# A change to a kernel

A Trainium2 kernel in raw Bass. Each change is traced through the code before it is run; then its result is given, and at the end why.

## The inputs

From the reference program:

~~~python
D_MODEL = 1024
BATCH = 1
SEQ = 512
DEPTH = 2
CHUNK = 64
D_MIX = D_MODEL
D_CONV = D_MIX // 2
D_POOL = D_MIX - D_CONV
CONV_HEADS = 8
CONV_WIDTH = 31
POOL_WINDOWS = (2, 4, 8, 16)
N_POOL_GROUPS = len(POOL_WINDOWS)
POOL_GROUP = D_POOL // N_POOL_GROUPS
D_IN = 2 * D_CONV + D_POOL
PEER_HEADS = 8
N_KEYS = 128
N_EXPERTS = N_KEYS * N_KEYS
D_KEY = 256
D_HALF = D_KEY // 2
PEER_TOPK = 16
PEER_BLOCK = 128
EPS = 1e-6
kernel_name = "hybrid_conv_pool_peer_encoder"
_drawn_inputs = setup_inputs
def setup_inputs(seed: int = 0) -> dict:
    key = jax.random.key(seed)
    ks = jax.random.split(key, 24)
    f32 = jnp.float32
    D = D_MODEL
    def nrm(k, shape, scale):
        return jax.random.normal(k, shape, f32) * scale
    return {
        "x": nrm(ks[0], (BATCH, SEQ, D), 1.0),
        "c": nrm(ks[1], (BATCH, D), 1.0),
        "w_ada": nrm(ks[2], (DEPTH, D, 6 * D), 0.5 * D ** -0.5),
        "b_ada": nrm(ks[3], (DEPTH, 6 * D), 0.02),
        "norm1_g": 1.0 + nrm(ks[4], (DEPTH, D), 0.05),
        "norm2_g": 1.0 + nrm(ks[5], (DEPTH, D), 0.05),
        "w_in": nrm(ks[6], (DEPTH, D, D_IN), D ** -0.5),
        "w_out": nrm(ks[7], (DEPTH, D_MIX, D), D_MIX ** -0.5),
        "conv_w": nrm(ks[8], (DEPTH, CONV_WIDTH, D_CONV), CONV_WIDTH ** -0.5),
        "conv_b": nrm(ks[9], (DEPTH, D_CONV), 0.02),
        "conv_ln_g": 1.0 + nrm(ks[10], (DEPTH, D_CONV), 0.05),
        "conv_ln_b": nrm(ks[11], (DEPTH, D_CONV), 0.02),
        "pool_w": nrm(ks[12], (DEPTH, N_POOL_GROUPS, POOL_GROUP, POOL_GROUP), POOL_GROUP ** -0.5),
        "pool_b": nrm(ks[13], (DEPTH, N_POOL_GROUPS, POOL_GROUP), 0.02),
        "pool_scale": 1.0 + nrm(ks[14], (DEPTH, D_POOL), 0.1),
        "peer_wq": nrm(ks[15], (DEPTH, D, PEER_HEADS * D_KEY), D ** -0.5),
        "peer_keys": nrm(ks[16], (DEPTH, PEER_HEADS, 2, N_KEYS, D_HALF), D_HALF ** -0.5),
        "peer_u": nrm(ks[17], (DEPTH, N_EXPERTS, D), D ** -0.5),
        "peer_v": nrm(ks[18], (DEPTH, N_EXPERTS, D), (PEER_HEADS * PEER_TOPK) ** -0.5),
        "final_g": 1.0 + nrm(ks[19], (D,), 0.05),
    }
def setup_inputs(seed=0):
    import zlib
    import numpy as np
    out = dict(_drawn_inputs(seed))
    spreads = {}
    factors = {'norm1_g': 3.355,
     'norm2_g': 8.0,
     'conv_b': 8.0,
     'conv_ln_g': 5.498,
     'conv_ln_b': 8.0,
     'pool_b': 8.0,
     'peer_wq': 2.858,
     'peer_keys': 2.828,
     'peer_u': 3.158,
     'peer_v': 2.842}
    for name, (base, spread) in spreads.items():
        noise = np.random.default_rng([zlib.crc32(name.encode()), seed]).standard_normal(out[name].shape)
        drawn = base * np.exp(spread * noise) if base else spread * noise
        out[name] = __import__('jax').numpy.asarray(drawn.astype(out[name].dtype))
    for name, factor in factors.items():
        out[name] = (out[name] * factor).astype(out[name].dtype)
    return out
~~~

## The kernel

This version passes the check below. Parts that the changes do not touch are left out, as marked.

~~~python
from contextlib import ExitStack
import concourse.bass as bass
from concourse import mybir
ALU = mybir.AluOpType
ACT = mybir.ActivationFunctionType
AX_X = mybir.AxisListType.X
F32 = mybir.dt.float32
F32R = mybir.dt.float32r
F16 = mybir.dt.float16
U32 = mybir.dt.uint32
I32 = mybir.dt.int32
P = 128
LOWEST = -3.4028234e38
GATE_UP = 16384.0
COL_NORM1, COL_NORM2, COL_BADA = 0, 8, 16
COL_CONVB, COL_LNG, COL_LNB, COL_POOLB, COL_POOLS, COL_CONVW = 64, 68, 72, 76, 80, 84
def hybrid_encoder(nc, x_in, c_in, ada_t, win_t, wout_t, wq_t, u_t, v_t, keys_in, poolw_in, small_in,
                   finalg_in, ident_in, out):
    DEPTH, N_ADA = ada_t.shape[0], ada_t.shape[1]
    D = ada_t.shape[3]
    KC = D // P
    LAST = DEPTH - 1
    T = x_in.shape[2]
    N_WIN, N_WOUT, N_WQ, N_U, N_V = (w.shape[1] for w in (win_t, wout_t, wq_t, u_t, v_t))
    CONV = N_WIN // 3
    TAPS = 31
    WINDOWS = (2, 4, 8, 16)
    HEADS, TOPK = N_WQ // 2, 16
    SEGS = 2 * HEADS
    TT = T // P
    EPS = 1e-6
    RING = 4
# ... lines 33 to 42 left out
    for name, n in (("win", N_WIN), ("wout", N_WOUT), ("wq", N_WQ), ("u", N_U), ("v", N_V)):
        assert n % RING == 0
# ... lines 45 to 47 left out
    ROUNDS = CHUNKS // RING
    NEXT_SLOTS = 8
    NEXT_FROM = 3
    NEXT_ROUNDS = (N_ADA - NEXT_SLOTS) // RING
    ADA_FIRST = 2 * KC
# ... lines 53 to 72 stand in the diff
    g_dram = nc.dram_tensor("g_scratch", [GBLOCKS, P, N_U, GTOK], F32, kind="Internal").ap()
    ctx = ExitStack()
    with ctx:
        def sb(name, shape, dt=F32):
            return ctx.enter_context(nc.sbuf_tensor(name, shape, dt))
        def sem(name):
            return ctx.enter_context(nc.semaphore(name))
        x = sb("x", [P, KC, T])
        h = sb("h", [P, KC, T])
        h_hi = sb("h_hi", [P, KC, T], F32R)
        h_lo = sb("h_lo", [P, KC, T], F32R)
        ring = sb("ring", [P, RING, KC * P])
        w_hi = sb("w_hi", [P, 2, KC * P], F32R)
        w_lo = sb("w_lo", [P, 2, KC * P], F32R)
        v_hi = sb("v_hi", [P, 2, T], F32R)
        v_lo = sb("v_lo", [P, 2, T], F32R)
        norm_tmp = sb("norm_tmp", [P, 4, T])
        scratch = sb("scratch", [P, 32 * T])
        u_pad = sb("u_pad", [P, CONV, UPAD + T])
        z_pad = sb("z_pad", [P, CONV, ZPAD + T])
        keys = sb("keys", [P, SEGS * P])
        small = sb("small", [P, COL_CONVW + CONV * TAPS])
        ones = sb("ones", [P, P])
        ident = sb("ident", [P, P])
        iota_b = sb("iota_b", [P, P], F16)
        iota_f = sb("iota_f", [P, 16])
        inv_count = sb("inv_count", [P, 16])
        cond = sb("cond", [P, D])
        finalg = sb("finalg", [P, KC])
# ... lines 102 to 108 stand in the diff
            return scratch[:, at * T:(at + n) * T]
        mix = part(0, 8).rearrange("p (c t) -> p c t", t=T)
        sq = part(8, 8).rearrange("p (c t) -> p c t", t=T)
        conv_y = part(16, 4).rearrange("p (c t) -> p c t", t=T)
        pooled = part(20, 4).rearrange("p (c t) -> p c t", t=T)
        psum_a = part(24, 3)[:, 0:2 * (ZPAD + T)].rearrange("p (c t) -> p c t", t=ZPAD + T)
        conv_odd = part(27, 1)
        diag = norm_tmp[:, 0, :].rearrange("p (a t) -> p a t", t=P)
        sig = part(28, 2).rearrange("p (c t) -> p c t", t=T)
        poolw = part(30, 1).rearrange("p (g d) -> p g d", d=P)
        iota_i = part(31, 1)[:, 0:P].bitcast(I32)
        def tap(i):
            return part(8 + i // TT, 1)[:, i % TT * P:(i % TT + 1) * P] if i < TAPS else \
                part(31, 1)[:, (i - TAPS) * P:(i - TAPS + 1) * P]
        ada = part(16, 8).rearrange("p (s c) -> p s c", c=D)
        q_t = part(0, 16).rearrange("p (n t) -> p n t", t=T)
# ... lines 125 to 144 stand in the diff
        best = rest[:, 768:896].rearrange("p (s k) -> p s k", k=TOPK)
        bj = rest[:, 896:1024].bitcast(U32)
        ja_u = rest[:, 1024:1152].bitcast(U32)
        jb_u = rest[:, 1152:1280].bitcast(U32)
        ja_f = rest[:, 1280:1408].rearrange("p (s k) -> p s k", k=TOPK)
        jb_f = rest[:, 1408:1536].rearrange("p (s k) -> p s k", k=TOPK)
        gsum = rest[:, 1536:1536 + TT * HEADS]
        ginv = rest[:, 1600:1600 + TT * HEADS]
        big = u_pad[:, :, :].rearrange("p c t -> p (c t)")[:, 0:SEGS * P]
        big2 = z_pad[:, :, :].rearrange("p c t -> p (c t)")[:, 0:SEGS * P]
        def later(n):
            s = n % LATER_SLOTS
            if EARLY_LATER <= n < 3 * KC:
                return hf[:, s * D:(s + 1) * D]
            return part((0 if n < EARLY_LATER else 16) + 2 * s, 2)
        hb = hf.bitcast(F16)
        hot2 = hb[:, 0:2 * TOK * P].rearrange("p (b j i) -> p b j i", b=2, j=TOK)
        hot1 = hb[:, 2 * TOK * P:6 * TOK * P].rearrange("p (b j q i) -> p b j q i", b=2, j=TOK, q=2)
        bank = ctx.enter_context(nc.psum_tensor("bank", [P, 8, 512], F32))
# ... lines 164 to 170 left out
        diag_ready, spread, down_done = sem("diag_ready"), sem("spread"), sem("down_done")
        scaled, h_ready = sem("scaled"), sem("h_ready")
        dve_step, act_step, pool_step = sem("dve_step"), sem("act_step"), sem("pool_step")
# ... lines 174 to 194 left out
        ga_landed = [sem(f"ga_landed{s}") for s in range(RING)]
        g_landed = [sem(f"g_landed{s}") for s in range(2)]
        w_step, v_high, w_ready = sem("w_step"), sem("v_high"), sem("w_ready")
        own_ready, own_spread = sem("own_ready"), sem("own_spread")
# ... lines 199 to 205 stand in the diff
            eng.wait_ge(tile_landed[n % RING], 16 * ROUNDS * l + 16 * first + 16 * (n // RING) + 16)
        def wait_hi(eng, l, first, n):
            eng.wait_ge(split_hi, CHUNKS * l + RING * first + (n + 1))
        def wait_lo(eng, l, first, n):
# ... lines 210 to 216 left out
        def _(sp):
            sp.dma_start(x[:, :, :], x_in).then_inc(x_landed, 16)
            sp.dma_start(cond[:, :], c_in.to_broadcast([P, D])).then_inc(cond_landed, 16)
            sp.dma_start(finalg[:, :], finalg_in).then_inc(const_landed, 16)
            sp.dma_start(ident[:, :], ident_in).then_inc(const_landed, 16)
            with sp.Fori(0, ADA_FIRST // RING) as r:
                for s in range(RING):
                    sp.wait_ge(ada_used[s], r + 1)
                    sp.dma_start(ada[:, s, :], ada_t[0, RING * r + s]).then_inc(ada_landed[s], 16)
            def load_tile(l, src, i, first, n):
                sp.wait_ge(tile_used[n % RING], ROUNDS * l + first + (n // RING + 1))
                sp.dma_start(ring[:, n % RING, :], src[l, i]).then_inc(tile_landed[n % RING], 16)
            def load_later(n):
                sp.wait_ge(later_used[n % LATER_SLOTS], n // LATER_SLOTS + 1)
                sp.dma_start(later(n), ada_t[0, ADA_FIRST + n]).then_inc(later_landed[n % LATER_SLOTS], 16)
            with sp.Fori(0, DEPTH) as l:
# ... lines 233 to 241 left out
                with sp.If(l < 1):
                    sp.wait_ge(lo_ready_h, KC)
# ... lines 244 to 262 left out
                def load_next(turn, s):
                    sp.wait_ge(next_used[s], N_ADA // NEXT_SLOTS * l + turn + 1)
                    sp.dma_start(ada_next[:, s, :], ada_t[(l + 1) % DEPTH, NEXT_SLOTS * turn + s]).then_inc(next_landed[s], 16)
# ... lines 266 to 268 left out
                def up_rounds(start, end):
                    with sp.Fori(start, end) as r:
                        up_round(r)
                up_rounds(0, 1)
                with sp.If(l < LAST):
                    sp.wait_ge(score_ready, 4 * TT * l + 4 * TT)
                    for s in range(NEXT_SLOTS):
                        load_next(0 * l, s)
                    settle(sp)
                    up_rounds(1, NEXT_FROM)
                    with sp.Fori(0, NEXT_ROUNDS // 2) as q:
                        for half in range(2):
                            for s in range(RING):
                                load_next(q + 1, RING * half + s)
                            up_round(2 * q + (NEXT_FROM + half))
                with sp.Else():
                    up_rounds(1, NEXT_FROM + NEXT_ROUNDS)
                up_rounds(NEXT_FROM + NEXT_ROUNDS, N_U // RING)
                def load_back(first, n):
                    c, slot = RING * first + n, n % RING
                    sp.wait_ge(w_ready, N_V * l + RING * first + (n + 1))
                    if n % 2:
# ... lines 291 to 297 stand in the diff
                for s in range(RING):
                    sp.wait_ge(ga_stored[s], 16 * (N_U // RING) * l + 16 * (N_U // RING - 2) + 16)
                for n in range(RING):
                    load_back(0, n)
                for s in range(1, RING):
                    load_tile(l, v_t, s, 0, stages["v"] + s)
                for s in range(RING):
                    sp.wait_ge(ga_stored[s], 16 * (N_U // RING) * l + 16 * (N_U // RING) + 16)
                settle(sp)
                with sp.Fori(0, N_V // RING - 1) as r:
# ... lines 308 to 310 left out
            for k in range(KC):
                sp.wait_ge(out_ready, k + 1)
                sp.dma_start(out[:, k, :], h[:, k, :]).then_inc(out_stored, 16)
            sp.wait_ge(out_stored, 16 * KC)
        @block.tensor
        def _(pe):
# ... lines 317 to 322 left out
            def sums(of, n, k, last):
                return pe.matmul(bank[:, 0, :], ones[:, :], of[:, k, :], start=(n == 0), stop=(n == last))
            def sum_square(n_norm, k):
                pe.wait_ge(squared, KC * n_norm + (k + 1))
                mm = sums(sq, k, k, KC - 1)
                if k == KC - 1:
                    mm.then_inc(summed, 1)
# ... lines 330 to 332 left out
            def first_two(l, stage, order, h_base):
# ... lines 334 to 344 left out
                for n in range(2):
                    for i, k in enumerate(order):
                        if n == 0:
                            pe.wait_ge(lo_ready_h, 3 * KC * l + h_base + (i + 1))
                        mm = pe.matmul(bank[:, 2 + n, :], w_hi[:, n, k * P:(k + 1) * P], h_lo[:, k, :],
                                       start=False, stop=(i == KC - 1))
                    mm.then_inc(chunk_done, 1)
# ... lines 352 to 361 left out
            def other_half(l):
# ... lines 363 to 373 left out
                for n in range(2):
                    for k in range(CONV):
                        if n == 0:
                            pe.wait_ge(lo_ready_h, 3 * KC * l + KC + CONV + (k + 1))
                        mm = pe.matmul(bank[:, 2 + n, :], w_hi[:, n, k * P:(k + 1) * P], h_lo[:, k, :],
                                       start=False, stop=(k == CONV - 1))
                    mm.then_inc(chunk_done, 1)
            def product(l, first, n, to):
# ... lines 382 to 388 left out
                for k in range(KC):
                    mm = pe.matmul(to, w_lo[:, b, k * P:(k + 1) * P], h_hi[:, k, :], start=False, stop=(k == KC - 1))
                mm.then_inc(chunk_done, 1)
            for k in range(KC):
                sum_square(0, k)
            with pe.Fori(0, DEPTH) as l:
# ... lines 395 to 403 left out
                for k in range(TAPS):
                    mm = pe.matmul(bank[:, 1, :], tap(k), u_pad[:, CONV - 1, k:k + T], start=(k == 0), stop=(k == TAPS - 1))
                mm.then_inc(conv_last, 1)
# ... lines 407 to 410 left out
                for i in range(SHARED):
                    k = TAPS - SHARED + i
                    mm = pe.matmul(bank[:, 2, :], tap(TAPS + i), u_pad[:, CONV - 2, k:k + T],
                                   start=(i == 0), stop=(i == SHARED - 1))
                mm.then_inc(conv_part, 1)
                for n, j in enumerate([0, 1, CONV - 1, CONV - 2]):
# ... lines 417 to 420 left out
                    mm = sums(conv_y, n, j, CONV - 1)
                mm.then_inc(ln_summed, 1)
                pool_half(l, 0)
                pe.wait_ge(centered, CONV * l + CONV)
                for j in range(CONV):
                    pe.wait_ge(ln_squared, CONV * l + (j + 1))
                    mm = sums(sq, j, j, CONV - 1)
                mm.then_inc(ln_summed, 1)
# ... lines 429 to 447 left out
                for a in range(TT):
                    if a >= 2:
                        pe.wait_ge(score_ready, 4 * TT * l + 4 * (a - 1))
                    for s in range(SEGS):
                        mm = pe.matmul(bank[:, 4 * (a % 2) + s // 4, (s % 4) * P:(s % 4 + 1) * P],
                                       q_t[:, s, a * P:(a + 1) * P], keys_v[:, s, :], start=True, stop=True)
                        if s % 4 == 3:
                            mm.then_inc(score_product, 1)
# ... lines 456 to 464 left out
                for n, src in enumerate((i1_f, i2_f, gate)):
                    for a in range(TT):
                        mm = pe.transpose(bank[:, 2 + n, a * P:(a + 1) * P], src[:, a, :], ident[:, :])
                mm.then_inc(turned, 1)
                for s in range(RING):
                    up_chunk(RETRIEVING // RING + 1, s)
                with pe.Fori(0, LATE // RING) as r:
                    for s in range(RING):
                        up_chunk(r + EARLY // RING, s)
                        b = s % 2
                        pe.wait_ge(hot_ready, LATE * l + RING * r + s + 1)
                        pe.wait_ge(gate_copied, LATE * l + RING * r + s + 1)
                        for j in range(TOK):
                            to = bank[:, 2 + 2 * b + j // PER_BANK, (j % PER_BANK) * P:(j % PER_BANK + 1) * P]
                            for q in range(2):
                                mm = pe.matmul(to, hot2[:, b, j, :], hot1[:, b, j, q, :], start=(q == 0), stop=(q == 1))
                        mm.then_inc(gate_product, 1)
                with pe.Fori((EARLY + LATE) // RING, N_U // RING) as r:
                    for s in range(RING):
                        up_chunk(r, s)
                def down_chunk(r, s, first=False):
                    b = s % 2
                    wait_hi(pe, l, r, stages["v"] + s)
                    pe.wait_ge(w_ready, N_V * l + RING * r + (s + 1 + RING))
                    for k in list(range(2, KC)) + [0, 1]:
                        if first and k == 0:
                            pe.wait_ge(gelu_done, N_U * l + N_U + 2)
                        for part_w in (v_hi, v_lo):
                            pe.matmul(bank[:, k, 0:TD], w_hi[:, b, k * P:(k + 1) * P], part_w[:, b, 0:TD],
                                      start=(first and part_w is v_hi), stop=False)
                    wait_lo(pe, l, r, stages["v"] + s)
                    for k in range(KC):
                        mm = pe.matmul(bank[:, k, 0:TD], w_lo[:, b, k * P:(k + 1) * P], v_hi[:, b, 0:TD],
                                       start=False, stop=False)
                    mm.then_inc(chunk_done, 1)
                pe.wait_ge(gate_copied, LATE * l + LATE + 2)
                for s in range(RING):
                    down_chunk(0, s, first=(s == 0))
                with pe.Fori(1, N_V // RING - 1) as r:
                    for s in range(RING):
                        down_chunk(r, s)
                for s in range(RING - 1):
                    down_chunk(N_V // RING - 1, s)
                r, s = N_V // RING - 1, RING - 1
                b = s % 2
# ... lines 510 to 522 stand in the diff
                for k in range(KC - SUM_LAG, KC):
                    sum_square(2 * l + 2, k)
            spread_roots(ROOTS * DEPTH)
        @block.scalar
        def _(act):
            def copy(to, of):
                return act.activation(to, of, ACT.Copy)
# ... lines 530 to 545 left out
            with act.Fori(0, DEPTH) as l:
                def hi(first, n):
                    wait_landed(act, l, first, n)
                    wait_product(act, l, first, n - 2)
                    copy(w_hi[:, n % 2, :], ring[:, n % RING, :]).then_inc(split_hi, 1)
# ... lines 551 to 567 left out
                for n in range(N_WIN):
# ... lines 569 to 574 left out
                    if n >= 2 * CONV:
                        copy(z_pad[:, n - 2 * CONV, ZPAD:], bank[:, 2 + n % 6, :]).then_inc(z_ready, 1)
                    hi(0, n + 2)
                    for i in range(PE_TAPS * n // (N_WIN - 1), min(PE_TAPS * (n + 1) // (N_WIN - 1), PE_TAPS)):
                        j, k = (CONV - 1, i) if i < TAPS else (CONV - 2, i - SHARED)
                        at = COL_CONVW + j * TAPS + k
                        act.activation(tap(i), ident[:, :], ACT.Copy, scale=small[:, at:at + 1]).then_inc(taps_made, 1)
# ... lines 582 to 584 left out
                for g in range(CONV):
                    act.wait_ge(mix_b_ready, CONV * l + (g + 1))
                    copy(h_hi[:, CONV + g, :], mix[:, CONV + g, :]).then_inc(hi_ready_h, 1)
# ... lines 588 to 591 left out
                def split_mix(j):
                    act.wait_ge(mix_a_ready, CONV * l + (j + 1))
                    copy(h_hi[:, j, :], mix[:, j, :]).then_inc(hi_ready_h, 1)
# ... lines 595 to 611 left out
                for n in range(N_WQ):
                    hi(0, stages["wq"] + n + 2)
                    copy(q_t[:, n, :], bank[:, 2 + n % 6, :]).then_inc(q_ready, 1)
                for s in range(LATER_SLOTS):
                    act.wait_ge(later_used[s], LATER // LATER_SLOTS + 1)
                for a in range(TT):
                    for b in range(4):
                        act.wait_ge(score_product, 4 * TT * l + (4 * a + b + 1))
                        copy(scores[:, a, 4 * b:4 * b + 4, :],
                             bank[:, 4 * (a % 2) + b, :].rearrange("p (s k) -> p s k", k=P)).then_inc(score_ready, 1)
                def gelu(r, s):
# ... lines 623 to 625 left out
                    act.dma_start(ga_dram[RING * r + s], norm_tmp[:, s, :]).then_inc(ga_stored[s], 16)
                act.preload_act_table(ACT.Gelu)
                with act.Fori(0, RETRIEVING // RING) as r:
# ... lines 629 to 632 left out
                act.activation(gate[:, :, :], gate[:, :, :], ACT.Exp).then_inc(exp_done, 1)
                act.preload_act_table(ACT.Gelu)
                for r in range(RETRIEVING // RING, EARLY // RING):
                    for s in range(RING):
# ... lines 637 to 645 stand in the diff
                        r = 2 * GCH // RING * pair + (EARLY + GCH * b + n) // RING
                        s = (GCH * b + n) % RING
                        hi(r, stages["u"] + s + 2)
                        gelu(r, s)
                        act.wait_ge(gate_product, LATE * l + 2 * GCH * pair + (GCH * b + n + 3))
                        if n == 0:
                            act.wait_ge(g_stored[b], 16 * G_OF[b] * l + 16 * pair + 16)
                        for half in range(TOK // PER_BANK):
                            t0 = n * TOK + half * PER_BANK
                            ins = act.activation(g_out[:, b, :, t0:t0 + PER_BANK],
                                                 bank[:, 2 + 2 * (s % 2) + half, :].rearrange("p (t i) -> p i t", i=P),
                                                 ACT.Copy, scale=1.0 / GATE_UP)
                        ins.then_inc(gate_copied, 1)
                    act.wait_ge(gate_copied, LATE * l + 2 * GCH * pair + (GCH * b + GCH + 2))
                    act.dma_start(g_dram[2 * pair + b], g_out[:, b, :, :]).then_inc(g_stored[b], 16)
                with act.Fori(0, GBLOCKS // 2) as pair:
                    for b in range(2):
                        gate_block(pair, b)
                gate_block(GBLOCKS // 2, 0)
                with act.Fori((EARLY + LATE) // RING, N_U // RING - 1) as r:
                    for s in range(RING):
                        hi(r, stages["u"] + s + 2)
                        gelu(r, s)
                def split_v(r, n):
# ... lines 670 to 680 stand in the diff
                    with act.Fori(start, end) as r:
                        for s in range(RING):
                            split_v(r, s + 2)
                            hi(r, stages["v"] + s + 2)
                high_rounds(0, N_V // RING - 1)
                for s in range(RING - 2):
                    split_v(N_V // RING - 1, s + 2)
                    hi(N_V // RING - 1, stages["v"] + s + 2)
# ... lines 689 to 692 left out
        def _(pool):
# ... lines 694 to 696 left out
            pool.tensor_copy(iota_f[:, :], iota_i[:, 0:16]).then_inc(pool_step, 1)
            pool.tensor_copy(iota_b[:, :], iota_i).then_inc(consts_made, 1)
            pool.memset(row_base[:, :], 0.0).then_inc(consts_made, 1)
            pool.wait_ge(consts_made, 3)
# ... lines 701 to 706 stand in the diff
                pool.memset(z_pad[:, :, 0:ZPAD], 0.0)
                pool.memset(psum_a[:, :, 0:ZPAD], 0.0).then_inc(pads_zeroed, 1)
                pool.wait_ge(pads_zeroed, l + 1)
                def lo(first, n):
                    wait_hi(pool, l, first, n)
                    pool.tensor_tensor(w_lo[:, n % 2, :], ring[:, n % RING, :], w_hi[:, n % 2, :].bitcast(F32),
                                       ALU.subtract).then_inc(tile_used[n % RING], 1)
                for n in range(OWN_LOW, N_WIN + RING):
                    lo(0, n)
# ... lines 716 to 736 stand in the diff
            steps = [0]
            POOL_STEPS = sum(w.bit_length() - 1 + 2 for w in WINDOWS)
            STEPS = 3 * 5 + 4 + (CONV - 1) * TAPS - SHARED + 1 + POOL_STEPS + TT * (5 * (SEGS + HEADS) + 12) + 14
            for s in range(RING):
# ... lines 741 to 745 left out
            dve.nop().then_inc(w_ready, RING)
            dve.nop().then_inc(rows_used, ROWS)
            dve.wait_ge(consts_made, 4)
            dve.tensor_scalar(inv_count[:, :], iota_f[:, :], 1.0, None, ALU.add).then_inc(dve_step, 1)
            dve.wait_ge(dve_step, 1)
# ... lines 751 to 761 stand in the diff
                                         accum_out=mod_sum[:, ADA_FIRST + n:ADA_FIRST + n + 1])\
                   .then_inc(later_used[n % LATER_SLOTS], 1)
            def wait_later(n):
                for s in range(LATER_SLOTS):
                    dve.wait_ge(later_used[s], n // LATER_SLOTS + 1)
            def modulate(s, m):
                dve.scalar_tensor_tensor(ada[:, s, :], ada[:, s, :], 1.0, cond[:, :], ALU.mult, ALU.mult,
                                         accum_out=mod_sum[:, bass.ds(m, 1)]).then_inc(ada_used[s], 1)
# ... lines 770 to 776 left out
            def count(ins):
                steps[0] += 1
                ins.then_inc(dve_step, 1)
            def rstd(l, n_root, width):
                v, r0, r, t = (norm_tmp[:, 1, n * TT:(n + 1) * TT] for n in range(4))
                def link(ins):
                    count(ins)
                    dve.wait_ge(dve_step, STEPS * l + (FIRST + steps[0]))
                for a in range(TT):
                    cols = slice(a * P, (a + 1) * P)
                    ins = dve.scalar_tensor_tensor(norm_tmp[:, 2, cols], bank[:, 0, cols], 1.0 / width, ident[:, :],
                                                   ALU.mult, ALU.mult, accum_out=t[:, a:a + 1])
                link(ins)
                dve.tensor_scalar(v, t, EPS, None, ALU.add).then_inc(var_ready, 1)
# ... lines 791 to 795 left out
                dve.tensor_tensor(diag, ident[:, :].unsqueeze(1).to_broadcast([P, TT, P]),
                                  r.unsqueeze(2).to_broadcast([P, TT, P]), ALU.mult).then_inc(diag_ready, 1)
# ... lines 798 to 808 left out
            with dve.Fori(0, DEPTH) as l:
                def link(ins):
                    count(ins)
                    dve.wait_ge(dve_step, STEPS * l + (FIRST + steps[0]))
                def lo_h(n_norm, n, col):
                    for k in range(KC):
                        dve.wait_ge(hi_ready_h, 3 * KC * l + (n + k + 1))
                        dve.scalar_tensor_tensor(h_lo[:, k, :], h[:, k, :], mod[:, col + k:col + k + 1],
                                                 h_hi[:, k, :].bitcast(F32), ALU.add, ALU.subtract).then_inc(lo_ready_h, 1)
# ... lines 818 to 829 left out
                def gains(which, col, gain):
                    dve.scalar_tensor_tensor(coef[:, which, :], mod[:, col:col + KC], 1.0, small[:, gain:gain + KC],
                                             ALU.add, ALU.mult).then_inc(coef_ready, 1)
# ... lines 833 to 835 left out
                def lo(n):
                    wait_hi(dve, l, 0, n)
                    dve.tensor_tensor(w_lo[:, n % 2, :], ring[:, n % RING, :], w_hi[:, n % 2, :].bitcast(F32),
                                      ALU.subtract).then_inc(tile_used[n % RING], 1)
# ... lines 840 to 859 left out
                def pool_mix():
                    for g in range(CONV):
                        dve.wait_ge(pool_product, CONV * l + (g + 1))
                        dve.tensor_scalar(mix[:, CONV + g, :], bank[:, 4 + g, :], small[:, COL_POOLB + g:COL_POOLB + g + 1],
                                          small[:, COL_POOLS + g:COL_POOLS + g + 1], ALU.add, ALU.mult).then_inc(mix_b_ready, 1)
# ... lines 865 to 868 left out
                def conv(j, n_taps):
                    dve.wait_ge(u_ready, CONV * l + (j + 1))
                    for k in range(n_taps):
# ... lines 872 to 874 left out
                        if k >= 2:
                            dve.wait_ge(dve_step, STEPS * l + (FIRST + steps[0] - 1))
# ... lines 877 to 888 left out
                    dve.wait_ge(dve_step, STEPS * l + (FIRST + steps[0]))
# ... lines 890 to 918 left out
                for j in range(CONV):
                    dve.scalar_tensor_tensor(conv_y[:, j, :], bank[:, 0, :], -1.0 / (CONV * P), conv_y[:, j, :],
                                             ALU.mult, ALU.add).then_inc(centered, 1)
# ... lines 922 to 926 left out
                for j in range(CONV):
                    dve.tensor_tensor(conv_y[:, j, :], conv_y[:, j, :], r, ALU.mult).then_inc(normed, 1)
# ... lines 929 to 933 left out
                for n in range(N_WOUT):
                    wait_product(dve, l, 0, stages["wout"] + n)
                    dve.scalar_tensor_tensor(x[:, n, :], bank[:, 2 + n % 6, :], mod[:, 2 * KC + n:2 * KC + n + 1],
                                             x[:, n, :], ALU.mult, ALU.add).then_inc(x_new, 1)
# ... lines 938 to 953 left out
                def every(n, make):
                    for s in range(n):
                        count(make(s))
                    dve.wait_ge(dve_step, STEPS * l + (FIRST + steps[0]))
# ... lines 958 to 973 left out
                def next_modulation(n):
                    settle(dve)
                    with dve.If(l < LAST):
                        for m in range(nexts[0], nexts[0] + n):
                            slot, turn = m % NEXT_SLOTS, m // NEXT_SLOTS
                            dve.wait_ge(next_landed[slot], 16 * (N_ADA // NEXT_SLOTS) * l + 16 * turn + 16)
                            dve.scalar_tensor_tensor(ada_next[:, slot, :], ada_next[:, slot, :], 1.0, cond[:, :],
                                                     ALU.mult, ALU.mult, accum_out=mod_sum[:, m:m + 1])\
                               .then_inc(next_used[slot], 1)
                    nexts[0] += n
                for a in range(TT):
# ... lines 985 to 997 left out
                    count(dve.tensor_scalar(ja_u, bj, 4, None, ALU.logical_shift_right))
                    link(dve.tensor_scalar(jb_u, bj, TOPK - 1, None, ALU.bitwise_and))
                    count(dve.tensor_copy(idx_f[:, :, :], idx_u[:, :, :]))
                    count(dve.tensor_copy(ja_f.rearrange("p s k -> p (s k)"), ja_u))
                    link(dve.tensor_copy(jb_f.rearrange("p s k -> p (s k)"), jb_u))
                    for half, (jf, to) in enumerate(((ja_f, i1_f), (jb_f, i2_f))):
                        link(dve.tensor_tensor(eq_4, jf.unsqueeze(3).to_broadcast(shape4),
                                               iota_f[:, :].unsqueeze(1).unsqueeze(1).to_broadcast(shape4), ALU.is_equal))
                        link(dve.tensor_tensor(eq_4, eq_4, i2[:, :, half, :].unsqueeze(2).to_broadcast(shape4), ALU.mult))
                        link(dve.tensor_reduce(to[:, a, :].rearrange("p (h k) -> p h k", k=TOPK), eq_4, AX_X, ALU.add))
                        next_modulation(3 if a < TT - 1 else 2)
                    dve.tensor_tensor(gate[:, a, :].rearrange("p (h k) -> p h k", k=TOPK), best[:, :, :],
                                      best[:, :, 0:1].to_broadcast([P, HEADS, TOPK]), ALU.subtract).then_inc(retrieved, 1)
                    dve.wait_ge(retrieved, TT * l + (a + 1))
                assert nexts[0] == N_ADA, nexts
                dve.wait_ge(exp_done, l + 1)
                gate_v = gate.rearrange("p a (h k) -> p (a h) k", k=TOPK)
                link(dve.tensor_reduce(gsum, gate_v, AX_X, ALU.add))
                link(dve.reciprocal(ginv, gsum))
                dve.tensor_tensor(gate_v, gate_v, ginv.unsqueeze(2).to_broadcast([P, TT * HEADS, TOPK]), ALU.mult)\
                   .then_inc(gate_ready, 1)
                row_f, cell_f = rest[:, 512:512 + PICKS], rest[:, 768:768 + PICKS]
                link(dve.scalar_tensor_tensor(row_f, i1_f[:, TT - 1, :], float(P), i2_f[:, TT - 1, :], ALU.mult, ALU.add))
                count(dve.tensor_scalar(cell_f, row_f, float(T), own_token[:, 0:1], ALU.mult, ALU.add))
                link(dve.tensor_scalar(row_f, row_f, row_base[:, 0:1], None, ALU.add))
                count(dve.tensor_copy(picked[0].bitcast(U32), row_f))
                count(dve.tensor_copy(picked[1].bitcast(U32), cell_f))
                count(dve.tensor_scalar(row_base[:, :], row_base[:, :], float(N_U * P), None, ALU.add))
                dve.wait_ge(gate_ready, l + 1)
# ... lines 1027 to 1038 stand in the diff
                        b = s % 2
                        wait_hi(dve, l, r + (stages["u"] + EARLY) // RING, s)
                        dve.tensor_tensor(w_lo[:, b, :], ring[:, s, :], w_hi[:, b, :].bitcast(F32), ALU.subtract)\
                           .then_inc(tile_used[s], 1)
                        dve.wait_ge(gate_product, LATE * l + RING * r + (s + 1))
                        for j in range(TOK):
                            t = RING * TOK * r + (s * TOK + j)
                            col = bass.ds(t, 1)
                            dve.tensor_scalar(hot2[:, b, j, :], iota_b[:, :], i2_t[:, col], None, ALU.is_equal)
                            for q, g_part in enumerate((ghi_t, glo_t)):
# ... lines 1049 to 1066 stand in the diff
                        wait_hi(dve, l, r + stages["u"] // RING, s)
                        dve.tensor_tensor(w_lo[:, s % 2, :], ring[:, s, :], w_hi[:, s % 2, :].bitcast(F32), ALU.subtract)\
# ... lines 1069 to 1075 stand in the diff
                    ga = ga_in[:, s % RING, :].rearrange("p (b t) -> p b t", t=GTOK)
                    dve.tensor_tensor(ga, ga, g_in[:, s // 2 % 2, :, s % 2 * GTOK:(s % 2 + 1) * GTOK], ALU.mult)\
                       .then_inc(w_step, 1)
# ... lines 1079 to 1085 stand in the diff
                       .then_inc(tile_used[s], 1)
                def step(r, s, own, last=False):
                    low_halves(r, s)
                    if not last:
                        weights(r, s + 1)
                    if own:
                        own(r, s)
                def rounds(start, end, own):
# ... lines 1094 to 1109 stand in the diff
                for s in range(RING):
                    step(N_V // RING - 1, s, None, s == RING - 1)
                for k in range(KC):
                    dve.wait_ge(down_done, KC * l + (k + 1))
                    dve.scalar_tensor_tensor(x[:, k, :], bank[:, k, :], mod[:, 5 * KC + k:5 * KC + k + 1],
                                             x[:, k, :], ALU.mult, ALU.add).then_inc(x_new, 1)
                assert steps[0] == STEPS, steps
# ... lines 1117 to 1119 left out
def kernel(**inputs):
# ... lines 1121 to 1124 left out
    D = inputs["w_ada"].shape[1]
    KC = D // P
# ... lines 1127 to 1164 left out
~~~

## The check

Each version is built for the chip and then run in the instruction-level simulator with its race detector on. The run must end, and the outputs must be finite and agree with the reference within bounds. A version can fail by a data race, a semaphore race, a deadlock, NaN or inf, wrong values, a read of memory that it has not written, or a refusal by the build. The simulator fills memory that was never written with NaN and refuses most reads of bytes that still belong to an earlier tile. The race detector takes semaphore waits and drains, with what follows from them, as order. Queue order serves between TensorE's matmuls and transposes, except in the row-tile case below; on another engine it does not order a compute instruction's write after an earlier compute instruction's read, whatever the distance. It also counts as data races, when nothing orders them, two engines on one PSUM bank and 32-partition quadrant, reads included; two matmuls from different row tiles of one tiling mode into one bank and quadrant; and two Pool instructions in which different Q7 cores both read or both write the same 16 partitions, the cores being counted from each operand's start partition. A wait on an engine's compute instruction covers its earlier compute instructions. Most reads of SBUF or PSUM bytes last written under another tensor's name are refused, padding included.

## Change 1, to the kernel above

~~~diff
--- before.py
+++ after.py
@@ -53,20 +53,24 @@
     LATER = N_ADA - ADA_FIRST
     ADA_EARLY = 2
     RETRIEVING = 14 * N_U // 32
-    OWN = 64
+    OWN = 96
     TD = T - OWN
     PICKS = HEADS * TOPK
-    PER_ROW = P // OWN
-    TURNS = PICKS // PER_ROW
-    ROWS = 3
+    SPARE = P - OWN
+    THIRDS = OWN // SPARE
+    TURNS = PICKS - SPARE
+    ROWS = 4
     TOK = 8
-    EARLY, LATE = RETRIEVING + 2 * RING, TD // TOK
     GTOK = 64
-    GBLOCKS = TD // GTOK
+    GBLOCKS = -(-TD // GTOK)
+    TG = GBLOCKS * GTOK
+    EARLY, LATE = RETRIEVING + 2 * RING, TG // TOK
     G_OF = [(GBLOCKS + 1) // 2, GBLOCKS // 2]
-    ADD_FIRST = 9
+    ADD_FIRST = 6
+    CELLS_AHEAD = 20
+    PER_THIRD = TURNS // THIRDS // ROWS
     ADD_LAST = ADD_FIRST + TURNS // ROWS
-    assert TURNS % ROWS == 1
+    assert TURNS == THIRDS * SPARE and ROWS == RING and ADD_LAST < N_V // RING
     GCH = GTOK // TOK
     PER_BANK = 512 // P
     ga_dram = nc.dram_tensor("ga_scratch", [N_U, P, T], F32, kind="Internal").ap()
@@ -102,7 +106,6 @@
         mod_sum = sb("mod_sum", [P, N_ADA])
         mod = sb("mod", [P, N_ADA])
         coef = sb("coef", [P, 2, KC])
-        fold = sb("fold", [P, OWN])
         row_base = sb("row_base", [P, 1])
         own_token = sb("own_token", [P, 1])
         def part(at, n):
@@ -125,20 +128,21 @@
         ada_next = part(0, 2 * NEXT_SLOTS).rearrange("p (s c) -> p s c", c=D)
         scores = part(16, 16).rearrange("p (a s k) -> p a s k", a=TT, s=SEGS)
         g_out = part(0, 32).rearrange("p (b i t) -> p b i t", b=2, t=GTOK)
-        ga_in = part(0, RING)[:, 0:RING * TD].rearrange("p (s t) -> p s t", t=TD)
-        g_in = part(RING, RING)[:, 0:RING * TD].rearrange("p (s b t) -> p s b t", s=2, b=GBLOCKS)
-        own_y = part(28, 2)
+        ga_in = part(0, RING)[:, 0:RING * TG].rearrange("p (s t) -> p s t", t=TG)
+        g_in = part(RING, RING)[:, 0:RING * TG].rearrange("p (s b t) -> p s b t", s=2, b=GBLOCKS)
+        own_y = [part(26 + 2 * n, 2) for n in range(THIRDS)]
+        folds = [part(22, 1)[:, n * OWN:(n + 1) * OWN] for n in range(THIRDS)]
         v_rows = v_t.rearrange("l e p d -> (l e p) d")
         ga_cells = ga_dram.rearrange("e p t -> (e p t)").unsqueeze(1)
         u_flat, z_flat = (t[:, :, :].rearrange("p c t -> p (c t)") for t in (u_pad, z_pad))
-        own_rows = [u_flat[:, 0:D], u_flat[:, D:2 * D], z_flat[:, 0:D]]
+        own_rows = [u_flat[:, 0:D], u_flat[:, D:2 * D], z_flat[:, 0:D], part(24, 2)]
         picked = [z_flat[:, D + n * PICKS:D + (n + 1) * PICKS] for n in range(3)]
-        i1_t, i2_t, ghi_t, glo_t = (keys[:, n * T:n * T + TD] for n in range(4))
-        own_i, own_e, own_g, own_w = (keys[:, n * T + TD:(n + 1) * T] for n in range(4))
+        i1_t, i2_t, ghi_t, glo_t = (keys[:, n * T:n * T + TG] for n in range(4))
         keys_v = keys[:, :].rearrange("p (s k) -> p s k", k=P)
         hf = h[:, :, :].rearrange("p c t -> p (c t)")
         i1_f, i2_f, gate = (hf[:, n * T:(n + 1) * T].rearrange("p (a m) -> p a m", a=TT) for n in range(3))
         rest = hf[:, 3 * T:8 * T]
+        own_i, own_e, own_g, own_w = (rest[:, 1792 + n * TURNS:1792 + (n + 1) * TURNS] for n in range(4))
         vals = rest[:, 0:256].rearrange("p (s k) -> p s k", k=TOPK)
         idx_u = rest[:, 256:512].bitcast(U32).rearrange("p (s k) -> p s k", k=TOPK)
         idx_f = rest[:, 512:768].rearrange("p (s k) -> p s k", k=TOPK)
@@ -199,7 +203,7 @@
         cells_landed = [sem(f"cells_landed{n}") for n in range(ROWS)]
         rows_landed = [sem(f"rows_landed{n}") for n in range(ROWS)]
         rows_used, own_done = sem("rows_used"), sem("own_done")
-        own_weighed = sem("own_weighed")
+        own_weighed, folds_made = sem("own_weighed"), sem("folds_made")
         out_ready, out_stored = sem("out_ready"), sem("out_stored")
         ROOTS = 3
         def wait_landed(eng, l, first, n):
@@ -291,7 +295,7 @@
                         pair = n // 2 % 2
                         sp.dma_start(g_in[:, pair, :, :], g_dram[:, :, bass.ds(RING * first + (n - 1), 2), :]
                                      .rearrange("b p c t -> p b (c t)")).then_inc(g_landed[pair], 16)
-                    sp.dma_start(ga_in[:, slot, :], ga_dram[c][:, 0:TD]).then_inc(ga_landed[slot], 16)
+                    sp.dma_start(ga_in[:, slot, :], ga_dram[c][:, 0:TG]).then_inc(ga_landed[slot], 16)
                 load_tile(l, v_t, 0, 0, stages["v"])
                 for b in range(2):
                     sp.wait_ge(g_stored[b], 16 * G_OF[b] * l + 16 * G_OF[b] + 16)
@@ -510,13 +514,16 @@
                 wait_hi(pe, l, r, stages["v"] + s)
                 wait_lo(pe, l, r, stages["v"] + s)
                 pe.wait_ge(w_ready, N_V * l + RING * r + (s + 1 + RING))
+                pe.wait_ge(folds_made, l + 1)
                 pe.wait_ge(own_done, l + 1)
                 for k in range(KC):
                     for w_part, v_part in ((w_hi, v_hi), (w_hi, v_lo), (w_lo, v_hi)):
                         pe.matmul(bank[:, k, 0:TD], w_part[:, b, k * P:(k + 1) * P], v_part[:, b, 0:TD],
                                   start=False, stop=(w_part is w_lo))
-                    pe.matmul(bank[:, k, TD:T], own_y[:, k * P:(k + 1) * P], fold[:, :], start=True, stop=True)\
-                      .then_inc(down_done, 1)
+                    for n in range(THIRDS):
+                        mm = pe.matmul(bank[:, k, TD:T], own_y[n][:, k * P:(k + 1) * P], folds[n],
+                                       start=(n == 0), stop=(n == THIRDS - 1))
+                    mm.then_inc(down_done, 1)
                     if k >= SUM_LAG:
                         sum_square(2 * l + 2, k - SUM_LAG)
                 pe.nop(nofuse=True).then_inc(chunk_done, 1)
@@ -637,9 +644,10 @@
                         hi(r, stages["u"] + s + 2)
                         gelu(r, s)
                 act.wait_ge(own_ready, l + 1)
-                for half in range(PER_ROW):
-                    for own, of in zip((own_i, own_e, own_g), picked):
-                        act.dma_start(own[half * OWN:(half + 1) * OWN, :], of[P - OWN:P, half * TURNS:(half + 1) * TURNS])\
+                for own, of in zip((own_i, own_e, own_g), picked):
+                    act.dma_start(own[0:OWN, :], of[SPARE:P, 0:TURNS]).then_inc(own_spread, 16)
+                    for n in range(THIRDS):
+                        act.dma_start(own[OWN:P, n * SPARE:(n + 1) * SPARE], of[SPARE + n:P:THIRDS, TURNS:PICKS])\
                            .then_inc(own_spread, 16)
                 def gate_block(pair, b):
                     for n in range(GCH):
@@ -670,11 +678,11 @@
                     b = n % 2
                     act.wait_ge(w_step, N_V * l + RING * r + (n + 1))
                     wait_product(act, l, r, stages["v"] + n - 2)
-                    copy(v_hi[:, b, 0:TD], ga_in[:, n % RING, :]).then_inc(v_high, 1)
+                    copy(v_hi[:, b, 0:TD], ga_in[:, n % RING, 0:TD]).then_inc(v_high, 1)
                 for s in range(RING):
                     if s >= 2:
                         act.wait_ge(w_step, N_V * l + (s - 1))
-                        copy(v_hi[:, s - 2, 0:TD], ga_in[:, s - 2, :]).then_inc(v_high, 1)
+                        copy(v_hi[:, s - 2, 0:TD], ga_in[:, s - 2, 0:TD]).then_inc(v_high, 1)
                     hi(N_U // RING - 1, stages["u"] + s + 2)
                     gelu(N_U // RING - 1, s)
                 def high_rounds(start, end):
@@ -701,6 +709,7 @@
             pool.iota(iota_i[:, 0:1], [[1, 1]], base=T - P, channel_multiplier=1).then_inc(pool_step, 1)
             pool.wait_ge(pool_step, 3)
             pool.tensor_copy(own_token[:, :], iota_i[:, 0:1]).then_inc(consts_made, 1)
+            SPREADS = 16 * 3 * (1 + THIRDS)
             for l in range(DEPTH):
                 pool.wait_ge(x_new, 2 * KC * l + KC)
                 pool.memset(u_pad[:, :, 0:UPAD], 0.0)
@@ -716,21 +725,24 @@
                 with pool.Fori(N_WIN // RING + 1, (stages["u"] + EARLY) // RING) as r:
                     for s in range(RING):
                         lo(r, s)
-                pool.wait_ge(own_spread, 96 * l + 96)
+                pool.wait_ge(own_spread, SPREADS * l + SPREADS)
                 def fetch_rows(n):
                     pool.wait_ge(rows_used, TURNS * l + n + 1)
                     pool.indirect_dma_start(own_rows[n % ROWS], None, v_rows,
                                             bass.IndirectOffsetOnAxis(ap=own_i[:, n:n + 1].bitcast(U32), axis=0))\
                         .then_inc(rows_landed[n % ROWS], 16)
                 def fetch_cells(n):
-                    pool.wait_ge(w_ready, N_V * l + RING * (ADD_FIRST - 1 + n // ROWS) + (n % ROWS + 2 + RING))
+                    pool.wait_ge(w_ready, N_V * l + n + 2 + RING)
                     pool.indirect_dma_start(own_w[:, n:n + 1], None, ga_cells,
                                             bass.IndirectOffsetOnAxis(ap=own_e[:, n:n + 1].bitcast(U32), axis=0))\
                         .then_inc(cells_landed[n % ROWS], 16)
                 for s in range(RING):
                     pool.wait_ge(ga_stored[s], 16 * (N_U // RING) * l + 16 * (N_U // RING) + 16)
+                for n in range(CELLS_AHEAD):
+                    fetch_cells(n)
                 for n in range(TURNS):
-                    fetch_cells(n)
+                    if n + CELLS_AHEAD < TURNS:
+                        fetch_cells(n + CELLS_AHEAD)
                     fetch_rows(n)
         @block.vector
         def _(dve):
@@ -751,11 +763,9 @@
             dve.reciprocal(inv_count[:, :], inv_count[:, :]).then_inc(dve_step, 1)
             dve.wait_ge(dve_step, 2)
             dve.wait_ge(const_landed, 32)
-            dve.tensor_tensor(fold[:, :], ident[:, 0:OWN], ident[:, OWN:P], ALU.add).then_inc(dve_step, 1)
-            dve.wait_ge(dve_step, 3)
             dve.wait_ge(x_landed, 16)
             dve.nop().then_inc(x_new, KC)
-            FIRST = 3
+            FIRST = 2
             def modulate_later(n):
                 dve.wait_ge(later_landed[n % LATER_SLOTS], 16 * (n // LATER_SLOTS) + 16)
                 dve.scalar_tensor_tensor(later(n), later(n), 1.0, cond[:, :], ALU.mult, ALU.mult,
@@ -1027,12 +1037,12 @@
                 link(dve.tensor_copy(picked[2], gate[:, TT - 1, :]))
                 dve.nop().then_inc(own_ready, 1)
                 dve.wait_ge(turned, l + 1)
-                count(dve.tensor_copy(i1_t, bank[:, 2, 0:TD]))
-                count(dve.tensor_copy(i2_t, bank[:, 3, 0:TD]))
-                gb = hf[:, 3 * T:4 * T].bitcast(F16)[:, 0:TD]
-                link(dve.tensor_scalar(gb, bank[:, 4, 0:TD], GATE_UP, None, ALU.mult))
+                count(dve.tensor_copy(i1_t, bank[:, 2, 0:TG]))
+                count(dve.tensor_copy(i2_t, bank[:, 3, 0:TG]))
+                gb = hf[:, 3 * T:4 * T].bitcast(F16)[:, 0:TG]
+                link(dve.tensor_scalar(gb, bank[:, 4, 0:TG], GATE_UP, None, ALU.mult))
                 link(dve.tensor_copy(ghi_t, gb))
-                link(dve.scalar_tensor_tensor(glo_t, bank[:, 4, 0:TD], GATE_UP, ghi_t, ALU.mult, ALU.subtract))
+                link(dve.scalar_tensor_tensor(glo_t, bank[:, 4, 0:TG], GATE_UP, ghi_t, ALU.mult, ALU.subtract))
                 settle(dve)
                 with dve.Fori(0, LATE // RING) as r:
                     for s in range(RING):
@@ -1049,18 +1059,18 @@
                                 ins = dve.tensor_scalar(hot1[:, b, j, q, :], iota_b[:, :], i1_t[:, col], g_part[:, col],
                                                         ALU.is_equal, ALU.mult)
                         ins.then_inc(hot_ready, 1)
-                WEIGHED = 1 + (TURNS + ROWS - 1) // ROWS
-                OF_SLOT = [TURNS // ROWS + (s < TURNS % ROWS) for s in range(ROWS)]
-                def weigh(n, slots):
-                    for s in range(slots):
-                        dve.wait_ge(cells_landed[s], 16 * OF_SLOT[s] * l + 16 * n + 16)
-                    cols = bass.ds(ROWS * n, slots)
+                WEIGHED = THIRDS + TURNS // ROWS
+                OF_SLOT = TURNS // ROWS
+                def weigh(n):
+                    for s in range(ROWS):
+                        dve.wait_ge(cells_landed[s], 16 * OF_SLOT * l + 16 * n + 16)
+                    cols = bass.ds(ROWS * n, ROWS)
                     dve.tensor_tensor(own_w[:, cols], own_w[:, cols], own_g[:, cols], ALU.mult).then_inc(own_weighed, 1)
-                def add(n, s):
-                    dve.wait_ge(rows_landed[s], 16 * OF_SLOT[s] * l + 16 * n + 16)
-                    dve.wait_ge(own_weighed, WEIGHED * l + n + 2)
+                def add(n, s, to):
+                    dve.wait_ge(rows_landed[s], 16 * OF_SLOT * l + 16 * n + 16)
+                    dve.wait_ge(own_weighed, WEIGHED * l + n + (THIRDS + 1))
                     dve.wait_ge(rows_used, TURNS * l + ROWS * n + (ROWS + s))
-                    dve.scalar_tensor_tensor(own_y, own_rows[s], own_w[:, bass.ds(ROWS * n + s, 1)], own_y,
+                    dve.scalar_tensor_tensor(to, own_rows[s], own_w[:, bass.ds(ROWS * n + s, 1)], to,
                                              ALU.mult, ALU.add).then_inc(rows_used, 1)
                 with dve.Fori((EARLY + LATE) // RING, N_U // RING) as r:
                     for s in range(RING):
@@ -1069,7 +1079,13 @@
                            .then_inc(tile_used[s], 1)
                 for b in range(2):
                     dve.wait_ge(g_stored[b], 16 * G_OF[b] * l + 16 * G_OF[b] + 16)
-                dve.memset(own_y, 0.0).then_inc(own_weighed, 1)
+                for to in own_y:
+                    dve.memset(to, 0.0).then_inc(own_weighed, 1)
+                for n, to in enumerate(folds):
+                    dve.tensor_copy(to, ident[:, 0:OWN])
+                    every_third = slice(n, OWN, THIRDS)
+                    ins = dve.tensor_tensor(to[:, every_third], ident[:, every_third], ident[:, OWN:P], ALU.add)
+                ins.then_inc(folds_made, 1)
                 def weights(r, s):
                     dve.wait_ge(ga_landed[s % RING], 16 * (N_V // RING) * l + 16 * r + (16 * (s // RING) + 16))
                     dve.wait_ge(g_landed[s // 2 % 2], 16 * (N_V // RING) * l + 16 * r + (16 * (s // RING) + 16))
@@ -1079,7 +1095,7 @@
                 def low_halves(r, s):
                     b = s % 2
                     dve.wait_ge(v_high, N_V * l + RING * r + (s + 1))
-                    dve.tensor_tensor(v_lo[:, b, 0:TD], ga_in[:, s, :], v_hi[:, b, 0:TD].bitcast(F32), ALU.subtract)\
+                    dve.tensor_tensor(v_lo[:, b, 0:TD], ga_in[:, s, 0:TD], v_hi[:, b, 0:TD].bitcast(F32), ALU.subtract)\
                        .then_inc(w_ready, 1)
                     wait_hi(dve, l, r + stages["v"] // RING, s)
                     dve.tensor_tensor(w_lo[:, b, :], ring[:, s, :], w_hi[:, b, :].bitcast(F32), ALU.subtract)\
@@ -1094,16 +1110,16 @@
                     with dve.Fori(start, end) as r:
                         for s in range(RING):
                             step(r, s, own)
-                def late_add(r, s):
-                    if s < ROWS:
+                def late_add(to):
+                    def of(r, s):
                         if s == 0:
-                            weigh(r - ADD_FIRST, ROWS)
-                        add(r - ADD_FIRST, s)
+                            weigh(r - ADD_FIRST)
+                        add(r - ADD_FIRST, s, to)
+                    return of
                 weights(0, 0)
                 rounds(0, ADD_FIRST, None)
-                rounds(ADD_FIRST, ADD_LAST, late_add)
-                weigh(TURNS // ROWS + 0 * l, TURNS % ROWS)
-                add(TURNS // ROWS + 0 * l, 0)
+                for n, to in enumerate(own_y):
+                    rounds(ADD_FIRST + n * PER_THIRD, ADD_FIRST + (n + 1) * PER_THIRD, late_add(to))
                 dve.wait_ge(rows_used, TURNS * l + TURNS + ROWS)
                 dve.nop().then_inc(own_done, 1)
                 rounds(ADD_LAST, N_V // RING - 1, None)
~~~

### Trace

1. The hunks in order.
 - Constants: OWN 64→96, so TD=416, SPARE=32, THIRDS=3, TURNS=96, ROWS=4, GBLOCKS=7, TG=448, EARLY=64, LATE=56, G_OF=[4,3], ADD_FIRST=6, CELLS_AHEAD=20, PER_THIRD=8, ADD_LAST=30.
 - The SBUF tensor `fold` goes.
 - Views: `ga_in`/`g_in` use TG; `own_y` becomes parts 26-31, `folds` part 22, a fourth `own_rows` is part(24, 2), and `own_i/e/g/w` move from `keys` to `rest`.
 - A new semaphore `folds_made`.
 - SP loads TG columns.
 - PE: wait on `folds_made`, and three fold matmuls per bank.
 - ACT: 3×4 spread DMAs; `v_hi` copies from 0:TD.
 - Pool: SPREADS=192; new waits in `fetch_cells`; cells are fetched 20 ahead of rows.
 - DVE: FIRST=2; TG in the gate tables; `weigh`, `add`, the memsets, the folds and the round split.

2. Constants. TD was 448 and GBLOCKS 7, and TG is 448 now, so `hot`, `gate_block` and `g_dram` keep their trips: LATE=56 gives 14 rounds, and 64+56=120≤128. The asserts read 96 == 3·32, 4 == 4 and 30 < 32. One `dve_step` increment left the prologue and FIRST fell 3→2, so the counts agree.

3. Placement of `own_i..own_w`. `rest` is hf[1536:4096]; the four sit at rest 1792..2176, hf 3328..3712. `hot2` covers hf 0..1024, `hot1` 1024..3072, `gb` 1536..1760, and `ginv` ends at rest 1632. No overlap. Every column is written: rows 0:96 take 96 columns, and rows 96:128 take three blocks of 32. `own_w` is written a column at a time on all 128 partitions. The spread sends 12 DMAs, 192 increments, matching `SPREADS`, and the wait takes the total.

4. Mapping of picks. Partition p<96 holds token 416+p, picks 0..95. Partition 96+m, column block n, reads source row `SPARE + n` + 3m, own token n+3m. The slice 32+n:128:3 has 32 rows for n=0,1,2. `folds[n]` adds `ident[:, OWN:P]` at columns n, n+3, ..., so row 96+m meets token n+3m. Each `own_y[n]` takes 8 rounds × 4 = 32 columns, its own block. The arithmetic is right. The partition step of three is on a DMA's dim 0; the Trainium skill states the one-row rule for compute operands, and for DMA it only says the partition comes from dim 0.

5. PSUM. In bank k the `TD:T` group opens with `start=(n == 0)`, after the last 0:TD matmul. Bits of the whole bank clear, data stays, and nothing adds to 0:TD afterwards. The matmuls for n=1 and 2 find bits set on TD:T and accumulate. Closed by the start flag.

6. New scratch views against `g_out`, which covers all 32 parts. DVE waits both `g_stored` at 16·G_OF before the memsets and folds. Does Pool's row fetch into part(24, 2) also wait? `fetch_cells(0)` precedes it and needs `w_ready` at N_V·l+6, that is, two `low_halves` of this layer, which DVE runs after those waits. Closed. In the next layer `psum_a` waits `x_new` 16l+8, after every down product. The load of `poolw` (part 30) stands in lines left out, so its wait cannot be checked.

7. Folds on DVE: `dve.tensor_copy(to, ident[:, 0:OWN])`, then `tensor_tensor` into `to[:, every_third]`. The second write overlaps the first with no wait between. Both are DVE writes, and the second reads only `ident`. The check names write-after-read as the unordered case outside TensorE; this is write-after-write. The engine is FIFO, and the skill says the next op does not start until the pipe empties, but that one that is not held starts earlier, while denying that the DRAIN makes a dependent read safe. It remains a possible data race, not settled. PE's read is covered by `folds_made`.

8. Progress. At `add` number n the round is 6+n//4, and 25+n `low_halves` have run. Row n follows `fetch_cells(n+20)`, which needs n+22, and `rows_used` n+1, met by four initial counts and add n-4. For n=0, 22≤25; for n=40, 62≤65; for the last cell, 95, the count is 97≤128. No cycle.

9. Semaphores of the cells. `fetch_cells(n)` increments `cells_landed[n % ROWS]` by 16; `weigh(n)` waits `16 * OF_SLOT * l + 16 * n + 16` on each. Can two cell DMAs on one semaphore be in flight before the first one's wait?
 - Cell 0 starts after 2 `low_halves` and cell 4 after 6. Cells 8, 12 and 16 start after 10, 14 and 18. All use `cells_landed[0]`.
 - `weigh(0)` stands in round 6, step 0, after 25 `low_halves`. Nothing on Pool waits for `cells_landed`, and the `w_ready` values 6, 10, 14, 18 come before DVE's first wait on it.
 - So `weigh(0)` waits for 16 while five DMAs may be adding to that semaphore, 80 in all.

10. Did the earlier form have this? Its wait was RING·(ADD_FIRST−1+n//3)+(n%3+2+RING). Cell 3 needed 4·9+2=38 `low_halves`; `weigh(0)` stood after the 37th. Each later DMA on a semaphore thus started after DVE had waited for the one before. The new wait `n + 2 + RING` drops that link.

11. Does something else order the increments? The row fetches give Pool a wait on `rows_used`, but only from row 4, and cells 0..19 go out before any row. Being on one Pool queue does not serve: the skill says two DMAs in flight on one semaphore let a wait pass before the first has wholly landed. The wait for 16 can be met by parts of cells 0 and 4, and `own_w[:, 0:4]` may be read before column 0 lands.

12. Rows. `rows_landed[s]` has one DMA in flight: row n+4 needs `rows_used` of add n, which waited `rows_landed`. Closed.

13. Weighing. Steps 9 to 11 give a fault that stands on every schedule, since no wait separates cells 0 and 4 on `cells_landed[0]`. Step 7 would come earlier in time, yet the printed rules do not settle it. The forecast is a semaphore race at the wait in `weigh`, with a data race over the fold writes as the second candidate.

Verdict before the run: it fails with a semaphore race (chance of passing: 14 in 100).

### Result

The version failed with a data race.

~~~text
RaceCondition: Single-core race (core 0)
WRITE(scratch) without proper synchronization with prior op WRITE(scratch) which is DVE instruction #2286, but this WRITE is only synchronized with DVE instructions through #2280.
Prior Instruction I-10050 : DVE TensorCopy out=[dt.float32@scratch_set+11264:[[16384, 128], [1, 96]]] in=[dt.float32@ident_set:[[128, 128], [1, 96]]] 
Current Instruction I-10051 : DVE TensorTensor out=[dt.float32@scratch_set+11264:[[16384, 128], [3, 32]]] in=[dt.float32@ident_set:[[128, 128], [3, 32]], dt.float32@ident_set+96:[[128, 128], [1, 32]]] op=AluOpType.add 
~~~

## Trying a fix

Step 7: I-10050 is the copy into `to` (96 columns), I-10051 the stride-three `tensor_tensor` over it; both are DVE, synchronized only through #2280, not #2286. As written, each pair needs a completion wait or an explicit drain between its two writes. Steps 9 to 11 show another fault: Pool must order `cells_landed` increments, keeping 20 ahead.

~~~diff
--- before.py
+++ after.py
@@ -734,4 +734,5 @@
                 def fetch_cells(n):
                     pool.wait_ge(w_ready, N_V * l + n + 2 + RING)
+                    pool.wait_ge(cells_landed[n % ROWS], 16 * (TURNS // ROWS) * l + 16 * (n // ROWS))
                     pool.indirect_dma_start(own_w[:, n:n + 1], None, ga_cells,
                                             bass.IndirectOffsetOnAxis(ap=own_e[:, n:n + 1].bitcast(U32), axis=0))\
@@ -749,5 +750,5 @@
             steps = [0]
             POOL_STEPS = sum(w.bit_length() - 1 + 2 for w in WINDOWS)
-            STEPS = 3 * 5 + 4 + (CONV - 1) * TAPS - SHARED + 1 + POOL_STEPS + TT * (5 * (SEGS + HEADS) + 12) + 14
+            STEPS = 3 * 5 + 4 + (CONV - 1) * TAPS - SHARED + 1 + POOL_STEPS + TT * (5 * (SEGS + HEADS) + 12) + 14 + THIRDS
             for s in range(RING):
                 dve.nop().then_inc(ada_used[s], 1)
@@ -1083,5 +1084,5 @@
                     dve.memset(to, 0.0).then_inc(own_weighed, 1)
                 for n, to in enumerate(folds):
-                    dve.tensor_copy(to, ident[:, 0:OWN])
+                    link(dve.tensor_copy(to, ident[:, 0:OWN]))
                     every_third = slice(n, OWN, THIRDS)
                     ins = dve.tensor_tensor(to[:, every_third], ident[:, every_third], ident[:, OWN:P], ALU.add)
~~~

`link` makes DVE wait for each copy before its overlapping write; three more steps per layer are added to `STEPS`. Pool now waits for cell n before it starts cell n+4 on the same semaphore, so no later increment can fill an earlier count, and that wait needs only already issued DMAs. The remaining risk is the left-out wait of the `poolw` load, since `own_y` now spans part 30. Chance of passing: 70 in 100.

The patched version failed with a data race.

~~~text
RaceCondition: Single-core race (core 0)
WRITE(scratch) without proper synchronization with prior op READ(scratch) which is PE instruction #8028, but this WRITE is only synchronized with PE instructions through #7998. The current op is SDMA packets on HWDGE queue of Activation (qActDynamicHW) engines 0,1,2,3,4,5,6,7,8,9,10,11,12,13,14,15 (#151 on engine 0).
Prior Instruction I-3590 :  PE Matmult out=[dt.float32@bank_set+416:[[4096, 128], [1, 96]]] in=[dt.float32@scratch_set+11456:[[16384, 128], [1, 96]], dt.float32@scratch_set+15360:[[16384, 128], [1, 128]]] start_tensor_calc=False stop_tensor_calc=True tile_size=(128, 128) tile_position=(0, 0)  update:S[down_done]++1
[cut]
~~~

### A second try, on top of the first

The run no longer reports the fold writes; another fault, which they hid, now shows. PE #8028 reads `folds[2]` at 11264 + 192 = 11456 and `own_y[2]` at 30·512 = 15360, with `down_done`. An Activation-queue DMA is synchronized only through PE #7998. Its own line is cut, so the load of `poolw`, which is part 30, is likely it. Of the two operands that this matmul reads, `own_y[2]` lies in part 30, where `poolw` lies, which points to part 30. Change 1 stretched `own_y` from parts 28-29 to 26-31, over `poolw`. The third accumulator needs a place outside that load. Parts 20-21 hold only `pooled` of the mixing stage and `g_out`, whose stores DVE awaits. An added ACT wait could block left-out work that PE needs.

~~~diff
--- before.py
+++ after.py
@@ -131,5 +131,5 @@
         ga_in = part(0, RING)[:, 0:RING * TG].rearrange("p (s t) -> p s t", t=TG)
         g_in = part(RING, RING)[:, 0:RING * TG].rearrange("p (s b t) -> p s b t", s=2, b=GBLOCKS)
-        own_y = [part(26 + 2 * n, 2) for n in range(THIRDS)]
+        own_y = [part(at, 2) for at in (26, 28, 20)]
         folds = [part(22, 1)[:, n * OWN:(n + 1) * OWN] for n in range(THIRDS)]
         v_rows = v_t.rearrange("l e p d -> (l e p) d")
~~~

Part 30 is then untouched by the accumulators, so an early load of `poolw` meets no fold matmul. Parts 20-21 are disjoint from `folds`, the fourth row buffer and both input rings. In the next layer the `pooled` writes should follow the `x_new` and `down_done` waits, as for `folds` in part 22. A left-out writer of parts 20-21, or a further hidden race, remains the risk; no count changes. Chance of passing: 77 in 100.

The patched version passed the check.

The patched version passed, so with all its edits the check finds no race; it was not run on a chip. The moved accumulator removes the scratch race. That its writer was the `poolw` load is a guess at left-out lines. "Parts 20-21 hold only `pooled` of the mixing stage and `g_out`" is false: `ada`, `scores` and `later` use them too. What orders the next writers of parts 20-21 stands partly in left-out lines, so their safety rests on the passing run and not on the printed code alone. The Pool wait, untested alone, gives up overlap: four cell fetches in flight at most.

## Why change 1 failed

The deciding rule comes from the check and the first message: waits and drains are order, and queue order is granted between TensorE's matmuls and transposes, except in the row-tile case, but not between compute instructions of another engine, so it does not serve for two overlapping DVE writes. Before the change, `fold` was built by one write, with a wait on `dve_step` after it.

The second run adds a rule of place: a view moved over another view's bytes inherits every later writer of them, and a load may start while the last products still read. Before the change, `own_y` in parts 28-29 lay clear of `poolw`.

For `cells_landed`, a later increment is safe if ordered after the wait or after the increments counted. The old `w_ready` count put it after the wait. No run tested this fault.

For a chip the fold writes are unclear. The Trainium skill's page on the Vector engine says that the next instruction does not start until the pipe is empty, but that one that is not held starts earlier, and also that the DRAIN is not a data-visibility fence; its measured cases are stale reads.

The trace in hindsight. Step 7 found the exact pair and then left it: "It remains a possible data race, not settled." It took the check's sentence about a write after a read as the whole rule outside TensorE. The same check takes its order from waits and drains, and the two printed lines have neither between them. That was enough to call the race.

Step 13 ranked `cells_landed` first, although it noted that the race of step 7 would come earlier in time. The missing order of steps 9 to 11 is real, but the count in step 9 is one short. Cells 0, 4, 8, 12 and 16 can all start before `weigh(0)`, and so can cell 20: it is fetched before row 0 and needs only 22 `low_halves`, while 25 have run at `weigh(0)`. So six DMAs, 96 in all, may add to `cells_landed[0]`. No run reported that fault. In the patched version each `fetch_cells` from cell 4 on waits for the full count of the fetch before it on its semaphore.

Step 6 came near the fault of the second run: it named the load of `poolw` in part 30 and said that its wait could not be checked. Step 13 did not carry that open point into the forecast. Laying the new `own_y` over a view with an unseen load was a risk to list there.

To carry over. When a change makes one engine other than TensorE write the same bytes twice, look for a wait or a drain that orders the second write after the first; this check does not take queue order as ordering them. When it also moves a view, list every other view of those bytes and what orders its next writer.
